# A change to a kernel

A Trainium2 kernel in raw Bass. Each change is traced through the code before it is run; then its result is given, and at the end why.

## The inputs

From the reference program:

~~~python
D_MODEL = 1024
BATCH = 1
SEQ = 256
DEPTH = 2
CHUNK = 64
HEAD_DIM = 64
N_Q_HEADS = D_MODEL // HEAD_DIM
GQA_GROUP = 8
N_KV_HEADS = N_Q_HEADS // GQA_GROUP
WINDOW = 128
WIN_CHUNKS = WINDOW // CHUNK
ROPE_THETA = 10000.0
CONV_CHANNELS = D_MODEL
CONV_WIDTH = 31
D_FF = 2816
FFN_CONV_WIDTH = 3
EPS = 1e-5
NEG_INF = -1e30
ATTN_W = N_Q_HEADS * HEAD_DIM
KV_W = N_KV_HEADS * HEAD_DIM
IN_PROJ = ATTN_W + 2 * KV_W + 2 * CONV_CHANNELS + 2 * D_MODEL
SPLITS = (ATTN_W, ATTN_W + KV_W, ATTN_W + 2 * KV_W, ATTN_W + 2 * KV_W + 2 * CONV_CHANNELS)
kernel_name = 'hybrid_swa_sink_conformer_conv_convffn'
_drawn_inputs = setup_inputs
def setup_inputs(seed: int = 0) -> dict:
    key = jax.random.key(seed)
    ks = jax.random.split(key, 20)
    f32 = jnp.float32
    def nrm(k, shape, scale):
        return jax.random.normal(k, shape, f32) * scale
    x = jax.random.normal(ks[0], (BATCH, SEQ, D_MODEL), f32)
    stream_offset = jax.random.randint(ks[1], (BATCH,), 0, 64, dtype=jnp.int32) * CHUNK
    positions = stream_offset[:, None] + jnp.arange(SEQ, dtype=jnp.int32)[None, :]
    return {
        'x': x,
        'positions': positions,
        'attn_norm_g': 1.0 + nrm(ks[2], (DEPTH, D_MODEL), 0.02),
        'w_in': nrm(ks[3], (DEPTH, D_MODEL, IN_PROJ), D_MODEL ** -0.5),
        'attn_sinks': nrm(ks[4], (DEPTH, N_Q_HEADS), 0.5),
        'w_attn_o': nrm(ks[5], (DEPTH, ATTN_W, D_MODEL), ATTN_W ** -0.5),
        'conv_dw_w': nrm(ks[6], (DEPTH, CONV_WIDTH, CONV_CHANNELS), CONV_WIDTH ** -0.5),
        'conv_dw_b': nrm(ks[7], (DEPTH, CONV_CHANNELS), 0.02),
        'conv_ln_g': 1.0 + nrm(ks[8], (DEPTH, CONV_CHANNELS), 0.02),
        'conv_ln_b': nrm(ks[9], (DEPTH, CONV_CHANNELS), 0.02),
        'w_conv_o': nrm(ks[10], (DEPTH, CONV_CHANNELS, D_MODEL), CONV_CHANNELS ** -0.5),
        'w_out': nrm(ks[11], (DEPTH, D_MODEL, D_MODEL), D_MODEL ** -0.5),
        'ffn_norm_g': 1.0 + nrm(ks[12], (DEPTH, D_MODEL), 0.02),
        'w_ffn_up': nrm(ks[13], (DEPTH, D_MODEL, 2 * D_FF), D_MODEL ** -0.5),
        'ffn_dw_w': nrm(ks[14], (DEPTH, FFN_CONV_WIDTH, 2 * D_FF), FFN_CONV_WIDTH ** -0.5),
        'ffn_dw_b': nrm(ks[15], (DEPTH, 2 * D_FF), 0.02),
        'w_ffn_down': nrm(ks[16], (DEPTH, D_FF, D_MODEL), D_FF ** -0.5),
        'final_norm_g': 1.0 + nrm(ks[17], (D_MODEL,), 0.02),
    }
def setup_inputs(seed=0):
    import zlib
    import numpy as np
    out = dict(_drawn_inputs(seed))
    spreads = {}
    factors = {'attn_norm_g': 4.548,
     'attn_sinks': 8.0,
     'conv_dw_b': 2.673,
     'conv_ln_g': 4.945,
     'conv_ln_b': 5.633,
     'ffn_norm_g': 2.891,
     'ffn_dw_b': 2.8,
     'final_norm_g': 2.871}
    for name, (base, spread) in spreads.items():
        noise = np.random.default_rng([zlib.crc32(name.encode()), seed]).standard_normal(out[name].shape)
        drawn = base * np.exp(spread * noise) if base else spread * noise
        out[name] = __import__('jax').numpy.asarray(drawn.astype(out[name].dtype))
    for name, factor in factors.items():
        out[name] = (out[name] * factor).astype(out[name].dtype)
    return out
~~~

## The kernel

This version passes the check below. Parts that the changes do not touch are left out, as marked.

~~~python
import concourse.bass as bass
from concourse import mybir
from contextlib import ExitStack
DEPTH, D_MODEL, SEQ = 2, 1024, 256
CHUNK, HEAD_DIM, N_HEADS, N_KV = 64, 64, 16, 2
CONV_WIDTH, D_FF = 31, 2816
THETA, EPS = 10000.0, 1e-5
P = 128
NT = D_MODEL // P
T = SEQ
FT = D_FF // P
N_CHUNKS = SEQ // CHUNK
N_PAIRS = N_HEADS // 2
GROUPS = N_CHUNKS * N_KV
GROUP_PAIRS = N_PAIRS // N_KV
BLOCKS = 16
UNIT = BLOCKS * P
RING = 3
U_GLU, U_KV, U_Q, U_GATE = 0, 8, 9, 13
U_AO, U_CO, U_OUT, U_FFN = 21, 25, 29, 33
FFN_STEPS = FT // 2
UNITS = U_FFN + 3 * FFN_STEPS
AHEAD = 2
USES = UNITS // RING
PA_G, PA_CB, PA_LG, PA_LB, PA_FG = 0, 8, 16, 24, 32
PA_CW = 40
PA_SINK = PA_CW + NT * CONV_WIDTH
PA_FW = PA_SINK + N_PAIRS
NPAR = PA_FW + 2 * FT * 4
C_FREQ, C_EPS, C_HALFPI, C_SWAP, C_ID = 0, 1, 2, 4, 132
NCONST = 260
TAPS = CONV_WIDTH
CONV_STEPS = TAPS * NT // 2
ROUNDING = 1.5 * 2.0 ** 23
PI_BELOW = 3.1415925
ANGLE_SCALES = (2 ** 20, 2 ** 10, 1)
TABLE_STEPS = 4 + 5 * len(ANGLE_SCALES)
# ... lines 38 to 40 left out
    for _ in range(2):
# ... lines 42 to 45 left out
def hybrid_encoder(nc, x_in, pos_in, const_in, par_in, gf_in, w_in, y_out):
    f32, f32r, i32 = mybir.dt.float32, mybir.dt.float32r, mybir.dt.int32
    ALU, ACT, AX = mybir.AluOpType, mybir.ActivationFunctionType, mybir.AxisListType
    ctx = ExitStack()
    with ctx:
        def sb(name, shape, dt=f32):
            return ctx.enter_context(nc.sbuf_tensor(name, shape, dt))
        def pb(name):
            return ctx.enter_context(nc.psum_tensor(name, [P, 2, T], f32))
        def sem(name):
            return ctx.enter_context(nc.semaphore(name))
        raw = [sb(f"raw{s}", [P, UNIT]) for s in range(RING)]
        whi = [sb(f"whi{s}", [P, UNIT], f32r) for s in range(RING)]
        wlo = [sb(f"wlo{s}", [P, UNIT], f32r) for s in range(RING)]
        x = sb("x", [P, NT, T])
        hh, hl = sb("hh", [P, NT, T], f32r), sb("hl", [P, NT, T], f32r)
        oh, ol = sb("oh", [P, NT, T], f32r), sb("ol", [P, NT, T], f32r)
        uh, ul = sb("uh", [P, NT, T], f32r), sb("ul", [P, NT, T], f32r)
        fh, fl = oh[:, 0:4, :], ol[:, 0:4, :]
        const = sb("const", [P, NCONST])
        ones = sb("ones", [P, P])
        par_all = sb("par_all", [P, DEPTH * NPAR])
        gf = sb("gf", [P, NT])
# ... lines 69 to 74 left out
        sq = qk[:, 0:2048].rearrange("p (n t) -> p n t", n=NT)
        h32 = qk[:, 2048:4096].rearrange("p (n t) -> p n t", n=NT)
# ... lines 77 to 83 left out
        less_top = sb("less_top", [P, GROUPS, GROUP_PAIRS, 2])
        mass = sb("mass", [P, GROUPS, GROUP_PAIRS, 2])
        whole, share = sb("whole", [P, GROUPS, GROUP_PAIRS]), sb("share", [P, GROUPS, GROUP_PAIRS])
        lnv, rstd, warm = sb("lnv", [P, T]), sb("rstd", [P, T]), sb("warm", [P, 1])
        qraw = [gate[:, 0, 4 + 2 * i:6 + 2 * i, :] for i in range(2)]
        rope_a = gate[:, 1, 4:6, :]
        up = gate[:, 0, 0:4, :].rearrange("p (a n) t -> p a n t", a=2)
        pos_i, turns = probs[0][:, 0:2, :].bitcast(i32), probsT[0][:, 2:4, :]
        ang, aabs = sb("ang", [P, 2, P])[:, :, :], sb("aabs", [P, 2, P])[:, :, :]
        pu = [pb(f"pu{s}") for s in range(RING)]
        ps = [pb(f"ps{i}") for i in range(2)]
        pt, po, pc = pb("pt"), pb("po"), pb("pc")
        down = [ps[0], ps[1], pt, pc]
        swish = [pt, pc]
        outputs = po[:, 0, :].rearrange("p (b t) -> p b t", b=GROUP_PAIRS)
        raw_in = [sem(f"raw_in{s}") for s in range(RING)]
        hi_ready = [sem(f"hi_ready{s}") for s in range(RING)]
        lo_ready = [sem(f"lo_ready{s}") for s in range(RING)]
        unit_done = [sem(f"unit_done{s}") for s in range(RING)]
        x_in_s = [sem(f"x_in{half}") for half in range(2)]
        c_in, pos_s, par_in_s = sem("const_in"), sem("pos_in"), sem("par_in")
        setup, table, act_table = sem("setup"), sem("table"), sem("act_table")
        par_ready, pad_zero = sem("par_ready"), sem("pad_zero")
        sq_ready, stat_done, ln_done, rstd_ready = sem("sq_ready"), sem("stat_done"), sem("ln_done"), sem("rstd_ready")
        h32_ready, hh_ready, hl_ready, x_ready = sem("h32_ready"), sem("hh_ready"), sem("hl_ready"), sem("x_ready")
# ... lines 109 to 113 left out
        xc_ready, t_ready, silu_ready, uh_ready, ul_ready = sem("xc_ready"), sem("t_ready"), sem("silu_ready"), sem("uh_ready"), sem("ul_ready")
# ... lines 115 to 117 left out
        y_ready, y_out_s = sem("y_ready"), sem("y_out")
        def uses(l, u):
            return l * USES + u // RING
        def finished(l, u):
            return uses(l, u) + 1
        def result_read(l, u):
            if u < U_KV:
                return u_ready, l * NT + u + 1
            if u < U_GATE:
# ... lines 127 to 134 left out
        block = ctx.enter_context(nc.Block())
        @block.sync
        def _(sp):
            for half in range(2):
                tiles = slice(NT // 2 * half, NT // 2 * half + NT // 2)
                sp.dma_start(x[:, tiles, :], x_in[:, tiles, :]).then_inc(x_in_s[half], 16)
            def load_unit(s, at):
                sp.dma_start(raw[s][:, :], w_in[at, :, :].rearrange("a p n -> p (a n)")).then_inc(raw_in[s], 16)
            for s in range(RING):
                load_unit(s, slice(s, s + 1))
            for r in range(1, DEPTH * USES):
                for s in range(RING):
                    sp.wait_ge(lo_ready[s], r)
                    load_unit(s, slice(r * RING + s, r * RING + s + 1))
            for half in range(2):
                sp.wait_ge(y_ready, NT // 2 * (half + 1))
                sp.dma_start(y_out[:, 4 * half:4 * half + 4, :], h32[:, 4 * half:4 * half + 4, :]).then_inc(y_out_s, 16)
            sp.wait_ge(y_out_s, 32)
        @block.gpsimd
        def _(pool):
            nc.gpsimd.memset(ones[:, :], 1.0 / D_MODEL).then_inc(setup, 1)
            nc.gpsimd.memset(upad[:, :, 0:CONV_WIDTH - 1], 0.0).then_inc(pad_zero, 1)
            def split_low(s, n):
                pool.wait_ge(hi_ready[s], n + 1)
                nc.gpsimd.tensor_tensor(wlo[s][:, :], raw[s][:, :], whi[s][:, :].bitcast(f32), ALU.subtract).then_inc(lo_ready[s], 1)
            for s in range(AHEAD):
                split_low(s, 0)
            for l in range(DEPTH):
                split_low(2, l * USES)
                for r in range(1, U_FFN // RING):
                    for s in range(RING):
                        split_low(s, l * USES + r)
# ... lines 167 to 171 left out
        @block.scalar
        def _(act):
            A = nc.scalar.activation
            act.dma_start(pos_i, pos_in.partition_broadcast(P)).then_inc(pos_s, 16)
            act.dma_start(const[:, :], const_in).then_inc(c_in, 16)
            act.dma_start(par_all[:, :], par_in).then_inc(par_in_s, 16)
            act.dma_start(gf[:, :], gf_in).then_inc(par_in_s, 16)
            def split_high(l, s, n):
                act.wait_ge(raw_in[s], (l * USES + n + 1) * 16)
                if l * USES + n > 0:
                    act.wait_ge(unit_done[s], l * USES + n)
                A(whi[s][:, :], raw[s][:, :], ACT.Copy).then_inc(hi_ready[s], 1)
            def next_high(l, u):
                if u + RING < UNITS:
                    split_high(l, (u + RING) % RING, (u + RING) // RING)
            def inverse_root(bank, stats, roots, out):
                A(warm[:, :], const[:, C_EPS:C_EPS + 1], ACT.Ln)
                act.wait_ge(stat_done, stats)
                A(lnv[:, :], bank, ACT.Ln, bias=const[:, C_EPS:C_EPS + 1]).then_inc(ln_done, 1)
                act.wait_ge(ln_done, roots)
                A(out, lnv[:, :], ACT.Exp, scale=-0.5).then_inc(rstd_ready, 1)
            def high_pair(high, ready, before, p, src):
                act.wait_ge(h32_ready, before + 2 * p + 2)
                A(high[:, 2 * p:2 * p + 2, :], src, ACT.Copy).then_inc(ready, 1)
            for p in range(NT // 2):
                act.wait_ge(x_in_s[p // 2], 16)
                A(sq[:, 2 * p:2 * p + 2, :], x[:, 2 * p:2 * p + 2, :], ACT.Square).then_inc(sq_ready, 1)
            act.wait_ge(c_in, 16)
            split_high(0, 0, 0)
            inverse_root(po[:, 0, :], 1, 1, po[:, 1, :])
            split_high(0, 1, 0)
            for l in range(DEPTH):
                par = par_all[:, l * NPAR:(l + 1) * NPAR]
                for p in range(NT // 2):
                    high_pair(hh, hh_ready, l * 2 * NT, p, down[p][:, :, :])
                split_high(l, 2, 0)
                for i in range(NT):
                    u = U_GLU + i
                    act.wait_ge(unit_done[u % RING], finished(l, u))
                    if i >= 2:
                        act.wait_ge(u_ready, l * NT + i - 1)
                    A(kvraw[:, i % 2, :], pu[u % RING][:, 1, :], ACT.Tanh, scale=0.5).then_inc(glu_tanh, 1)
                    if i == 2:
                        act.wait_ge(table, TABLE_STEPS)
                        A(sin[:, :], ang, ACT.Sin).then_inc(act_table, 1)
                        A(cos[:, :], aabs, ACT.Sin, scale=-1.0, bias=const[:, C_HALFPI:C_HALFPI + 1]).then_inc(act_table, 1)
# ... lines 218 to 280 left out
                    act.wait_ge(xc_ready, l * 4 + p + 1)
                    A(sq[:, 2 * p:2 * p + 2, :], cv[:, 2 * p:2 * p + 2, :], ACT.Square).then_inc(sq_ready, 1)
                next_high(l, U_AO + 2)
                inverse_root(ps[1][:, 0, :], l * 4 + 3, l * 3 + 2, ps[1][:, 1, :])
                for p in range(NT // 2):
                    act.wait_ge(t_ready, l * 4 + p + 1)
                    if p >= 2:
                        act.wait_ge(ul_ready, l * 8 + p - 1)
                    for t in (2 * p, 2 * p + 1):
                        last = A(swish[p % 2][:, t % 2, :], cv[:, t, :], ACT.Silu, scale=par[:, PA_LG + t:PA_LG + t + 1],
                                 bias=par[:, PA_LB + t:PA_LB + t + 1])
# ... lines 292 to 299 left out
                    A(sq[:, 2 * i:2 * i + 2, :], x[:, 2 * i:2 * i + 2, :], ACT.Square).then_inc(sq_ready, 1)
                    high_pair(uh, uh_ready, l * 2 * NT + NT, i, h32[:, 2 * i:2 * i + 2, :])
                    next_high(l, U_OUT + i)
                inverse_root(po[:, 0, :], l * 4 + 4, l * 3 + 3, rstd[:, :])
                def hidden_tile(k, ab, gcol, vcol, before=None, split=None):
                    act.wait_ge(up_ready, k + 1)
                    if before is not None:
# ... lines 307 to 337 left out
                if l < DEPTH - 1:
                    for s in range(AHEAD):
                        split_high(l, s, USES)
                for i in range(4):
                    act.wait_ge(x_ready, l * 8 + 4 + i + 1)
                    A(sq[:, 2 * i:2 * i + 2, :], x[:, 2 * i:2 * i + 2, :], ACT.Square).then_inc(sq_ready, 1)
                inverse_root(po[:, 0, :], l * 4 + 5, l * 3 + 4, po[:, 1, :])
        @block.vector
        def _(dve):
            V = nc.vector
            V.memset(vwin[CHUNK:P, 0, :], 0.0).then_inc(setup, 1)
            done = [0]
            def step(instruction):
                done[0] += 1
                instruction.then_inc(table, 1)
                dve.wait_ge(table, done[0])
            dve.wait_ge(pos_s, 16)
            dve.wait_ge(c_in, 16)
            step(V.tensor_copy(ang, pos_i))
            step(V.tensor_scalar(ang, ang, const[:, C_FREQ:C_FREQ + 1], None, ALU.mult))
            for scale in ANGLE_SCALES:
                parts = pi_parts(scale)
                step(V.tensor_scalar(turns, ang, 1.0 / sum(parts), ROUNDING, ALU.mult, ALU.add))
                step(V.tensor_scalar(turns, turns, -ROUNDING, None, ALU.add))
                for part in parts:
                    step(V.scalar_tensor_tensor(ang, turns, -part, ang, ALU.mult, ALU.add))
            step(V.tensor_scalar(ang, ang, PI_BELOW, -PI_BELOW, ALU.min, ALU.max))
            step(V.scalar_tensor_tensor(aabs, ang, -1.0, ang, ALU.mult, ALU.max))
            assert done[0] == TABLE_STEPS
            dve.wait_ge(par_in_s, 32)
            def normalise(l, gain, before, roots, hh_before):
                dve.wait_ge(rstd_ready, roots)
                def low(p):
                    dve.wait_ge(hh_ready, hh_before + p + 1)
                    V.tensor_tensor(hl[:, 2 * p:2 * p + 2, :], down[p][:, :, :],
                                    hh[:, 2 * p:2 * p + 2, :].bitcast(f32), ALU.subtract).then_inc(hl_ready, 1)
                for p in range(NT // 2):
                    for t in (2 * p, 2 * p + 1):
                        V.scalar_tensor_tensor(down[p][:, t % 2, :], x[:, t, :], gain[:, t:t + 1], po[:, 1, :],
                                               ALU.mult, ALU.mult).then_inc(h32_ready, 1)
                    if p:
                        low(p - 1)
                low(NT // 2 - 1)
            for l in range(DEPTH):
                par = par_all[:, l * NPAR:(l + 1) * NPAR]
                V.tensor_scalar(par[:, PA_CW:PA_CW + NT * CONV_WIDTH], par[:, PA_CW:PA_CW + NT * CONV_WIDTH], 0.5, None, ALU.mult).then_inc(par_ready, 1)
                for pairs in (top, less_top):
                    for g in range(N_KV):
                        sinks = par[:, PA_SINK + GROUP_PAIRS * g:PA_SINK + GROUP_PAIRS * (g + 1)]
                        V.tensor_copy(pairs[:, N_CHUNKS * g:N_CHUNKS * (g + 1), :, 1],
                                      sinks.unsqueeze(1).to_broadcast([P, N_CHUNKS, GROUP_PAIRS])).then_inc(par_ready, 1)
                normalise(l, par[:, PA_G:PA_G + NT], l * 2 * NT, l * 3 + 1, l * 8)
                dve.wait_ge(pad_zero, 1)
                dve.wait_ge(par_ready, l * 5 + 5)
                def glu(i):
# ... lines 393 to 428 left out
                        rows = slice(64 * odd, 64 * odd + 64)
                        split = [v[rows].rearrange("p n (c t) -> p n c t", c=N_CHUNKS) for v in (a, b)]
                        V.tensor_tensor(outs[odd], split[0], split[1], ALU.add).then_inc(rope_done, 1)
                dve.wait_ge(act_table, l * 2 + 2)
                dve.wait_ge(kv_raw, l + 1)
                rotate(0, pu[U_KV % RING][:, 0:1, :], 1, HEAD_DIM ** -0.5, [kr[:, g:g + 1, :].rearrange("p n (c t) -> p n c t", c=N_CHUNKS) for g in range(N_KV)])
                conv(42, 47)
# ... lines 436 to 495 left out
                for p in range(NT // 2):
                    dve.wait_ge(silu_ready, l * 4 + p + 1)
                    V.tensor_copy(uh[:, 2 * p:2 * p + 2, :], swish[p % 2][:, :, :]).then_inc(uh_ready, 1)
                    dve.wait_ge(uh_ready, l * 8 + p + 1)
                    V.tensor_tensor(ul[:, 2 * p:2 * p + 2, :], swish[p % 2][:, :, :], uh[:, 2 * p:2 * p + 2, :].bitcast(f32),
                                    ALU.subtract).then_inc(ul_ready, 1)
                merge_attention(3)
                dve.wait_ge(ul_ready, l * 8 + 4)
                for bank in down:
                    last = V.memset(bank[:, :, :], 0.0)
                last.then_inc(down_zero, 1)
# ... lines 507 to 515 left out
                    V.scalar_tensor_tensor(hl[:, 2 * i:2 * i + 2, :], y, 0.5, hh[:, 2 * i:2 * i + 2, :].bitcast(f32),
                                           ALU.mult, ALU.subtract).then_inc(hl_ready, 1)
                def split_low(s, n):
                    dve.wait_ge(hi_ready[s], l * USES + n + 1)
                    V.tensor_tensor(wlo[s][:, :], raw[s][:, :], whi[s][:, :].bitcast(f32), ALU.subtract).then_inc(lo_ready[s], 1)
                def input_low(p):
                    dve.wait_ge(uh_ready, l * 8 + 4 + p + 1)
                    V.tensor_tensor(ul[:, 2 * p:2 * p + 2, :], h32[:, 2 * p:2 * p + 2, :],
                                    uh[:, 2 * p:2 * p + 2, :].bitcast(f32), ALU.subtract).then_inc(ul_ready, 1)
                for i in range(4):
# ... lines 526 to 584 left out
                for i in range(4):
                    if i < 3:
                        dve.wait_ge(down_done, l * 3 + i + 1)
                    else:
                        dve.wait_ge(unit_done[2], l * USES + USES)
                    x2 = x[:, 2 * i:2 * i + 2, :]
                    V.tensor_tensor(x2, down[i][:, :, :], x2, ALU.add).then_inc(x_ready, 1)
            dve.wait_ge(rstd_ready, DEPTH * 3 + 1)
            for t in range(NT):
                V.scalar_tensor_tensor(h32[:, t, :], x[:, t, :], gf[:, t:t + 1], po[:, 1, :], ALU.mult, ALU.mult).then_inc(y_ready, 1)
        @block.tensor
        def _(pe):
            MM = nc.tensor.matmul
# ... lines 598 to 600 left out
                MM(out, whi[s][:, w], lo, start=False, stop=False, skip_group_check=accumulate)
                return MM(out, wlo[s][:, w], hi, start=False, stop=stop, skip_group_check=accumulate)
            def unit(s, uses_before, hi, lo, ready=None, between=None):
                pe.wait_ge(hi_ready[s], uses_before + 1)
                pe.wait_ge(lo_ready[s], uses_before + 1)
                for m in range(2):
                    if m == 1 and between is not None:
                        between()
# ... lines 609 to 613 left out
            def sum_pair(bank, src, p, sem, value):
                pe.wait_ge(sem, value)
                for t in (2 * p, 2 * p + 1):
                    last = MM(bank, ones[:, :], src[:, t, :], start=(t == 0), stop=(t == NT - 1), skip_group_check=True)
                if p == NT // 2 - 1:
                    last.then_inc(stat_done, 1)
                return last
            pe.wait_ge(setup, 2)
            for p in range(NT // 2):
                sum_pair(po[:, 0, :], sq, p, sq_ready, p + 1)
            pe.wait_ge(c_in, 16)
            swap, ident = const[:, C_SWAP:C_SWAP + P], const[:, C_ID:C_ID + P]
            for l in range(DEPTH):
                def standard(u, hi, lo, ready=None, between=None):
                    if u >= RING:
                        pe.wait_ge(*result_read(l, u - RING))
                    unit(u % RING, uses(l, u), hi, lo, ready, between)
                def parts_ready(high, high_before, low, low_before):
                    def ready(p):
                        pe.wait_ge(high, high_before + p + 1)
                        pe.wait_ge(low, low_before + p + 1)
                    return ready
# ... lines 636 to 674 left out
                def square_pair(p):
                    sum_pair(ps[1][:, 0, :], sq, p, sq_ready, l * 12 + 4 + p + 1)
                h_ready = parts_ready(hh_ready, l * 8, hl_ready, l * 8)
                for i in range(NT):
                    standard(U_GLU + i, hh, hl, h_ready if i == 0 else None)
                standard(U_KV, hh, hl)
                standard(U_Q, hh, hl)
                pe.wait_ge(kv_raw, l + 1)
# ... lines 683 to 716 left out
                for p in range(NT // 2):
                    square_pair(p)
                standard(U_AO + 3, oh, ol)
                u_parts = parts_ready(uh_ready, l * 8, ul_ready, l * 8)
                for i in range(4):
                    standard(U_CO + i, uh, ul, u_parts if i == 0 else None)
                merged = parts_ready(hh_ready, l * 8 + 4, hl_ready, l * 8 + 4)
                for i in range(4):
                    standard(U_OUT + i, hh, hl, merged if i == 0 else None)
                    if i >= 1:
                        sum_pair(po[:, 0, :], sq, i - 1, sq_ready, l * 12 + 8 + i)
                scaled = parts_ready(uh_ready, l * 8 + 4, ul_ready, l * 8 + 4)
                standard(U_FFN, uh, ul, scaled, lambda: sum_pair(po[:, 0, :], sq, 3, sq_ready, l * 12 + 12))
                pe.wait_ge(down_zero, l + 1)
                standard(U_FFN + 1, uh, ul)
# ... lines 732 to 739 left out
                def ffn_step(j, parity):
                    k = j * 2 + l * FT
                    n = l * USES + j
                    pe.wait_ge(up_ready, k - 1)
                    unit(2, n + 10, uh, ul)
                    pe.wait_ge(up_ready, k)
                    unit(0, n + 11, uh, ul)
                    pe.wait_ge(hi_ready[1], n + 12)
                    pe.wait_ge(lo_ready[1], n + 12)
                    down_unit(1, k - 2, 1 - parity)
                for r in range(FFN_STEPS // 2):
                    ffn_step(r * 2 + 1, 1)
                    ffn_step(r * 2 + 2, 0)
                pe.wait_ge(hi_ready[2], (l + 1) * USES)
                pe.wait_ge(lo_ready[2], (l + 1) * USES)
                pe.wait_ge(fh_ready, (l + 1) * FT)
                pe.wait_ge(fl_ready, (l + 1) * FT)
                for i in range(4):
# ... lines 758 to 763 left out
                        last.then_inc(unit_done[2], 1)
                    if i >= 2:
                        sum_pair(po[:, 0, :], sq, i - 2, sq_ready, l * 12 + 12 + i - 1)
                for p in (2, 3):
                    sum_pair(po[:, 0, :], sq, p, sq_ready, l * 12 + 12 + p + 1)
def kernel(**inputs):
    import numpy as np
    import concourse.bacc as bacc
    from concourse.bass_utils import run_bass_kernel_spmd
    a = {n: np.ascontiguousarray(v) for n, v in inputs.items()}
    def columns(v):
        v = v.reshape(v.shape[:-1] + (v.shape[-1] // P, P))
        return np.moveaxis(v, -1, 0)
# ... lines 777 to 780 left out
        for at, name in ((PA_G, "attn_norm_g"), (PA_CB, "conv_dw_b"), (PA_LG, "conv_ln_g"), (PA_LB, "conv_ln_b"), (PA_FG, "ffn_norm_g")):
# ... lines 782 to 787 left out
        w_in = a["w_in"][l].reshape(NT, P, -1, P)
# ... lines 789 to 797 left out
        down = a["w_ffn_down"][l].reshape(FFN_STEPS, 2, P, D_MODEL)
# ... lines 799 to 809 left out
    const = np.zeros((P, NCONST), np.float32)
    d = np.arange(P)
    const[:, C_FREQ] = THETA ** (-(d % 32) / 32.0)
    const[d ^ 32, C_SWAP + d] = np.where(d % 64 < 32, -1.0, 1.0)
    const[d, C_ID + d] = 1.0
    const[:, C_EPS], const[:, C_HALFPI] = EPS, np.pi / 2
    arrays = {
        "x_t": np.ascontiguousarray(columns(a["x"][0]).transpose(0, 2, 1)),
        "positions": a["positions"].reshape(1, SEQ) if a["positions"].dtype == np.int32 else a["positions"],
        "const": const,
# ... lines 820 to 824 left out
    args = [nc.dram_tensor("in_" + n, v.shape, mybir.dt.from_np(v.dtype), kind="ExternalInput").ap() for n, v in arrays.items()]
    out = nc.dram_tensor("out_y", (P, NT, SEQ), mybir.dt.float32, kind="ExternalOutput").ap()
# ... lines 827 to 831 left out
~~~

## The check

Each version is built for the chip and then run in the instruction-level simulator with its race detector on. The run must end, and the outputs must be finite and agree with the reference within bounds. A version can fail by a data race, a semaphore race, a deadlock, NaN or inf, wrong values, a read of memory that it has not written, or a refusal by the build. The simulator fills memory that was never written with NaN and refuses most reads of bytes that still belong to an earlier tile.

## Change 1, to the kernel above

~~~diff
--- before.py
+++ after.py
@@ -21,14 +21,16 @@
 FFN_STEPS = FT // 2
 UNITS = U_FFN + 3 * FFN_STEPS
 AHEAD = 2
+PIECES = 4
+PIECE = UNIT // PIECES
 USES = UNITS // RING
 PA_G, PA_CB, PA_LG, PA_LB, PA_FG = 0, 8, 16, 24, 32
 PA_CW = 40
 PA_SINK = PA_CW + NT * CONV_WIDTH
 PA_FW = PA_SINK + N_PAIRS
 NPAR = PA_FW + 2 * FT * 4
-C_FREQ, C_EPS, C_HALFPI, C_SWAP, C_ID = 0, 1, 2, 4, 132
-NCONST = 260
+C_FREQ, C_EPS, C_HALFPI, C_SWAP, C_ID, C_GAIN = 0, 1, 2, 4, 132, 260
+NCONST = 276
 TAPS = CONV_WIDTH
 CONV_STEPS = TAPS * NT // 2
 ROUNDING = 1.5 * 2.0 ** 23
@@ -84,7 +86,7 @@
         less_top = sb("less_top", [P, GROUPS, GROUP_PAIRS, 2])
         mass = sb("mass", [P, GROUPS, GROUP_PAIRS, 2])
         whole, share = sb("whole", [P, GROUPS, GROUP_PAIRS]), sb("share", [P, GROUPS, GROUP_PAIRS])
-        lnv, rstd, warm = sb("lnv", [P, T]), sb("rstd", [P, T]), sb("warm", [P, 1])
+        lnv, rstd = sb("lnv", [P, T]), sb("rstd", [P, T])
         qraw = [gate[:, 0, 4 + 2 * i:6 + 2 * i, :] for i in range(2)]
         rope_a = gate[:, 1, 4:6, :]
         up = gate[:, 0, 0:4, :].rearrange("p (a n) t -> p a n t", a=2)
@@ -97,11 +99,14 @@
         swish = [pt, pc]
         outputs = po[:, 0, :].rearrange("p (b t) -> p b t", b=GROUP_PAIRS)
         raw_in = [sem(f"raw_in{s}") for s in range(RING)]
+        piece_in = [[sem(f"piece_in{s}_{p}") for p in range(PIECES)] for s in range(RING)]
         hi_ready = [sem(f"hi_ready{s}") for s in range(RING)]
         lo_ready = [sem(f"lo_ready{s}") for s in range(RING)]
         unit_done = [sem(f"unit_done{s}") for s in range(RING)]
-        x_in_s = [sem(f"x_in{half}") for half in range(2)]
-        c_in, pos_s, par_in_s = sem("const_in"), sem("pos_in"), sem("par_in")
+        x_in_s = [sem(f"x_in{p}") for p in range(NT // 2)]
+        c_in, pos_s, gf_in_s = sem("const_in"), sem("pos_in"), sem("gf_in")
+        par_in_s = [sem(f"par_in{l}") for l in range(DEPTH)]
+        copied, x_kept, glu_scaled = sem("copied"), sem("x_kept"), sem("glu_scaled")
         setup, table, act_table = sem("setup"), sem("table"), sem("act_table")
         par_ready, pad_zero = sem("par_ready"), sem("pad_zero")
         sq_ready, stat_done, ln_done, rstd_ready = sem("sq_ready"), sem("stat_done"), sem("ln_done"), sem("rstd_ready")
@@ -120,6 +125,8 @@
             return l * USES + u // RING
         def finished(l, u):
             return uses(l, u) + 1
+        def split_count(n):
+            return n + PIECES
         def result_read(l, u):
             if u < U_KV:
                 return u_ready, l * NT + u + 1
@@ -135,32 +142,42 @@
         block = ctx.enter_context(nc.Block())
         @block.sync
         def _(sp):
-            for half in range(2):
-                tiles = slice(NT // 2 * half, NT // 2 * half + NT // 2)
-                sp.dma_start(x[:, tiles, :], x_in[:, tiles, :]).then_inc(x_in_s[half], 16)
             def load_unit(s, at):
                 sp.dma_start(raw[s][:, :], w_in[at, :, :].rearrange("a p n -> p (a n)")).then_inc(raw_in[s], 16)
-            for s in range(RING):
-                load_unit(s, slice(s, s + 1))
+            def load_piece(s, p):
+                at = slice(p * PIECE, (p + 1) * PIECE)
+                sp.dma_start(raw[s][:, at], w_in[s:s + 1, :, at].rearrange("a p n -> p (a n)")).then_inc(piece_in[s][p], 16)
+            for p in range(NT // 2):
+                sp.dma_start(x[:, 2 * p:2 * p + 2, :], x_in[:, 2 * p:2 * p + 2, :]).then_inc(x_in_s[p], 16)
+                load_piece(0, p)
+            for p in range(PIECES):
+                load_piece(1, p)
+            sp.dma_start(par_all[:, 0:NPAR], par_in[:, 0:NPAR]).then_inc(par_in_s[0], 16)
+            for p in range(PIECES):
+                load_piece(2, p)
             for r in range(1, DEPTH * USES):
                 for s in range(RING):
-                    sp.wait_ge(lo_ready[s], r)
+                    sp.wait_ge(lo_ready[s], split_count(r - 1))
                     load_unit(s, slice(r * RING + s, r * RING + s + 1))
-            for half in range(2):
-                sp.wait_ge(y_ready, NT // 2 * (half + 1))
-                sp.dma_start(y_out[:, 4 * half:4 * half + 4, :], h32[:, 4 * half:4 * half + 4, :]).then_inc(y_out_s, 16)
-            sp.wait_ge(y_out_s, 32)
+            for p in range(NT // 2):
+                sp.wait_ge(y_ready, 2 * p + 2)
+                sp.dma_start(y_out[:, 2 * p:2 * p + 2, :], h32[:, 2 * p:2 * p + 2, :]).then_inc(y_out_s, 16)
+            sp.wait_ge(y_out_s, 16 * (NT // 2))
         @block.gpsimd
         def _(pool):
             nc.gpsimd.memset(ones[:, :], 1.0 / D_MODEL).then_inc(setup, 1)
             nc.gpsimd.memset(upad[:, :, 0:CONV_WIDTH - 1], 0.0).then_inc(pad_zero, 1)
             def split_low(s, n):
-                pool.wait_ge(hi_ready[s], n + 1)
+                pool.wait_ge(hi_ready[s], split_count(n))
                 nc.gpsimd.tensor_tensor(wlo[s][:, :], raw[s][:, :], whi[s][:, :].bitcast(f32), ALU.subtract).then_inc(lo_ready[s], 1)
-            for s in range(AHEAD):
-                split_low(s, 0)
+            for s in range(RING):
+                for p in range(PIECES):
+                    at = slice(p * PIECE, (p + 1) * PIECE)
+                    pool.wait_ge(hi_ready[s], p + 1)
+                    nc.gpsimd.tensor_tensor(wlo[s][:, at], raw[s][:, at], whi[s][:, at].bitcast(f32), ALU.subtract).then_inc(lo_ready[s], 1)
             for l in range(DEPTH):
-                split_low(2, l * USES)
+                if l > 0:
+                    split_low(2, l * USES)
                 for r in range(1, U_FFN // RING):
                     for s in range(RING):
                         split_low(s, l * USES + r)
@@ -172,46 +189,66 @@
         @block.scalar
         def _(act):
             A = nc.scalar.activation
+            act.dma_start(const[:, :], const_in).then_inc(c_in, 16)
             act.dma_start(pos_i, pos_in.partition_broadcast(P)).then_inc(pos_s, 16)
-            act.dma_start(const[:, :], const_in).then_inc(c_in, 16)
-            act.dma_start(par_all[:, :], par_in).then_inc(par_in_s, 16)
-            act.dma_start(gf[:, :], gf_in).then_inc(par_in_s, 16)
             def split_high(l, s, n):
-                act.wait_ge(raw_in[s], (l * USES + n + 1) * 16)
-                if l * USES + n > 0:
-                    act.wait_ge(unit_done[s], l * USES + n)
+                act.wait_ge(raw_in[s], (l * USES + n) * 16)
+                act.wait_ge(unit_done[s], l * USES + n)
                 A(whi[s][:, :], raw[s][:, :], ACT.Copy).then_inc(hi_ready[s], 1)
             def next_high(l, u):
                 if u + RING < UNITS:
                     split_high(l, (u + RING) % RING, (u + RING) // RING)
+            def high_piece(s, p):
+                at = slice(p * PIECE, (p + 1) * PIECE)
+                act.wait_ge(piece_in[s][p], 16)
+                A(whi[s][:, at], raw[s][:, at], ACT.Copy).then_inc(hi_ready[s], 1)
+            def load_roots():
+                act.preload_act_table_set("natural_log_exp_and_others")
             def inverse_root(bank, stats, roots, out):
-                A(warm[:, :], const[:, C_EPS:C_EPS + 1], ACT.Ln)
                 act.wait_ge(stat_done, stats)
                 A(lnv[:, :], bank, ACT.Ln, bias=const[:, C_EPS:C_EPS + 1]).then_inc(ln_done, 1)
                 act.wait_ge(ln_done, roots)
                 A(out, lnv[:, :], ACT.Exp, scale=-0.5).then_inc(rstd_ready, 1)
+            def gained_high(l, p, src):
+                for t in (2 * p, 2 * p + 1):
+                    gain = const[:, C_GAIN + l * NT + t:C_GAIN + l * NT + t + 1]
+                    last = A(uh[:, t, :], src[:, t % 2, :], ACT.Copy, scale=gain)
+                last.then_inc(uh_ready, 1)
             def high_pair(high, ready, before, p, src):
                 act.wait_ge(h32_ready, before + 2 * p + 2)
                 A(high[:, 2 * p:2 * p + 2, :], src, ACT.Copy).then_inc(ready, 1)
+            load_roots()
+            act.wait_ge(c_in, 16)
             for p in range(NT // 2):
-                act.wait_ge(x_in_s[p // 2], 16)
+                act.wait_ge(x_in_s[p], 16)
+                gained_high(0, p, x[:, 2 * p:2 * p + 2, :])
+                high_piece(0, p)
                 A(sq[:, 2 * p:2 * p + 2, :], x[:, 2 * p:2 * p + 2, :], ACT.Square).then_inc(sq_ready, 1)
-            act.wait_ge(c_in, 16)
-            split_high(0, 0, 0)
-            inverse_root(po[:, 0, :], 1, 1, po[:, 1, :])
-            split_high(0, 1, 0)
+            high_piece(1, 0)
+            inverse_root(po[:, 0, :], 1, 1, rstd[:, :])
+            for p in range(1, PIECES):
+                high_piece(1, p)
+            act.dma_start(par_all[:, NPAR:2 * NPAR], par_in[:, NPAR:2 * NPAR]).then_inc(par_in_s[1], 16)
+            act.dma_start(gf[:, :], gf_in).then_inc(gf_in_s, 16)
             for l in range(DEPTH):
                 par = par_all[:, l * NPAR:(l + 1) * NPAR]
                 for p in range(NT // 2):
                     high_pair(hh, hh_ready, l * 2 * NT, p, down[p][:, :, :])
-                split_high(l, 2, 0)
+                if l == 0:
+                    for p in range(PIECES):
+                        high_piece(2, p)
+                else:
+                    split_high(l, 2, 0)
                 for i in range(NT):
                     u = U_GLU + i
-                    act.wait_ge(unit_done[u % RING], finished(l, u))
+                    if i == 0:
+                        act.wait_ge(glu_scaled, l + 1)
+                    else:
+                        act.wait_ge(unit_done[u % RING], finished(l, u))
                     if i >= 2:
                         act.wait_ge(u_ready, l * NT + i - 1)
                     A(kvraw[:, i % 2, :], pu[u % RING][:, 1, :], ACT.Tanh, scale=0.5).then_inc(glu_tanh, 1)
-                    if i == 2:
+                    if i == NT - 1 and l == 0:
                         act.wait_ge(table, TABLE_STEPS)
                         A(sin[:, :], ang, ACT.Sin).then_inc(act_table, 1)
                         A(cos[:, :], aabs, ACT.Sin, scale=-1.0, bias=const[:, C_HALFPI:C_HALFPI + 1]).then_inc(act_table, 1)
@@ -281,11 +318,12 @@
                     act.wait_ge(xc_ready, l * 4 + p + 1)
                     A(sq[:, 2 * p:2 * p + 2, :], cv[:, 2 * p:2 * p + 2, :], ACT.Square).then_inc(sq_ready, 1)
                 next_high(l, U_AO + 2)
+                load_roots()
                 inverse_root(ps[1][:, 0, :], l * 4 + 3, l * 3 + 2, ps[1][:, 1, :])
                 for p in range(NT // 2):
                     act.wait_ge(t_ready, l * 4 + p + 1)
                     if p >= 2:
-                        act.wait_ge(ul_ready, l * 8 + p - 1)
+                        act.wait_ge(ul_ready, l * 12 + 4 + p - 1)
                     for t in (2 * p, 2 * p + 1):
                         last = A(swish[p % 2][:, t % 2, :], cv[:, t, :], ACT.Silu, scale=par[:, PA_LG + t:PA_LG + t + 1],
                                  bias=par[:, PA_LB + t:PA_LB + t + 1])
@@ -300,6 +338,7 @@
                     A(sq[:, 2 * i:2 * i + 2, :], x[:, 2 * i:2 * i + 2, :], ACT.Square).then_inc(sq_ready, 1)
                     high_pair(uh, uh_ready, l * 2 * NT + NT, i, h32[:, 2 * i:2 * i + 2, :])
                     next_high(l, U_OUT + i)
+                load_roots()
                 inverse_root(po[:, 0, :], l * 4 + 4, l * 3 + 3, rstd[:, :])
                 def hidden_tile(k, ab, gcol, vcol, before=None, split=None):
                     act.wait_ge(up_ready, k + 1)
@@ -338,10 +377,16 @@
                 if l < DEPTH - 1:
                     for s in range(AHEAD):
                         split_high(l, s, USES)
+                load_roots()
                 for i in range(4):
                     act.wait_ge(x_ready, l * 8 + 4 + i + 1)
-                    A(sq[:, 2 * i:2 * i + 2, :], x[:, 2 * i:2 * i + 2, :], ACT.Square).then_inc(sq_ready, 1)
-                inverse_root(po[:, 0, :], l * 4 + 5, l * 3 + 4, po[:, 1, :])
+                    if l < DEPTH - 1:
+                        gained_high(l + 1, i, down[i][:, :, :])
+                    A(sq[:, 2 * i:2 * i + 2, :], down[i][:, :, :], ACT.Square).then_inc(sq_ready, 1)
+                if l < DEPTH - 1:
+                    for i in range(4):
+                        A(x[:, 2 * i:2 * i + 2, :], down[i][:, :, :], ACT.Copy).then_inc(x_kept, 1)
+                inverse_root(po[:, 0, :], l * 4 + 5, l * 3 + 4, rstd[:, :])
         @block.vector
         def _(dve):
             V = nc.vector
@@ -351,42 +396,64 @@
                 done[0] += 1
                 instruction.then_inc(table, 1)
                 dve.wait_ge(table, done[0])
-            dve.wait_ge(pos_s, 16)
-            dve.wait_ge(c_in, 16)
-            step(V.tensor_copy(ang, pos_i))
-            step(V.tensor_scalar(ang, ang, const[:, C_FREQ:C_FREQ + 1], None, ALU.mult))
-            for scale in ANGLE_SCALES:
+            def angle_reduced(scale):
                 parts = pi_parts(scale)
                 step(V.tensor_scalar(turns, ang, 1.0 / sum(parts), ROUNDING, ALU.mult, ALU.add))
                 step(V.tensor_scalar(turns, turns, -ROUNDING, None, ALU.add))
                 for part in parts:
                     step(V.scalar_tensor_tensor(ang, turns, -part, ang, ALU.mult, ALU.add))
-            step(V.tensor_scalar(ang, ang, PI_BELOW, -PI_BELOW, ALU.min, ALU.max))
-            step(V.scalar_tensor_tensor(aabs, ang, -1.0, ang, ALU.mult, ALU.max))
-            assert done[0] == TABLE_STEPS
-            dve.wait_ge(par_in_s, 32)
-            def normalise(l, gain, before, roots, hh_before):
-                dve.wait_ge(rstd_ready, roots)
+            def gained_low(l, p):
+                dve.wait_ge(uh_ready, l * 12 + p + 1)
+                for t in (2 * p, 2 * p + 1):
+                    gain = const[:, C_GAIN + l * NT + t:C_GAIN + l * NT + t + 1]
+                    last = V.scalar_tensor_tensor(ul[:, t, :], down[p][:, t % 2, :], gain, uh[:, t, :].bitcast(f32),
+                                                  ALU.mult, ALU.subtract)
+                last.then_inc(ul_ready, 1)
+            def normalise(l):
+                dve.wait_ge(rstd_ready, l * 3 + 1)
                 def low(p):
-                    dve.wait_ge(hh_ready, hh_before + p + 1)
+                    dve.wait_ge(hh_ready, l * 8 + p + 1)
                     V.tensor_tensor(hl[:, 2 * p:2 * p + 2, :], down[p][:, :, :],
                                     hh[:, 2 * p:2 * p + 2, :].bitcast(f32), ALU.subtract).then_inc(hl_ready, 1)
                 for p in range(NT // 2):
+                    if l > 0:
+                        dve.wait_ge(x_kept, (l - 1) * 4 + p + 1)
                     for t in (2 * p, 2 * p + 1):
-                        V.scalar_tensor_tensor(down[p][:, t % 2, :], x[:, t, :], gain[:, t:t + 1], po[:, 1, :],
+                        gain = const[:, C_GAIN + l * NT + t:C_GAIN + l * NT + t + 1]
+                        V.scalar_tensor_tensor(down[p][:, t % 2, :], down[p][:, t % 2, :], gain, rstd[:, :],
                                                ALU.mult, ALU.mult).then_inc(h32_ready, 1)
                     if p:
                         low(p - 1)
                 low(NT // 2 - 1)
+            dve.wait_ge(c_in, 16)
+            dve.wait_ge(pos_s, 16)
+            step(V.tensor_copy(ang, pos_i))
+            step(V.tensor_scalar(ang, ang, const[:, C_FREQ:C_FREQ + 1], None, ALU.mult))
+            angle_reduced(ANGLE_SCALES[0])
+            for p in range(NT // 2):
+                dve.wait_ge(x_in_s[p], 16)
+                V.tensor_copy(down[p][:, :, :], x[:, 2 * p:2 * p + 2, :]).then_inc(copied, 1)
+                dve.wait_ge(copied, p + 1)
+                gained_low(0, p)
+            angle_reduced(ANGLE_SCALES[1])
             for l in range(DEPTH):
                 par = par_all[:, l * NPAR:(l + 1) * NPAR]
+                normalise(l)
+                dve.wait_ge(unit_done[U_GLU % RING], finished(l, U_GLU))
+                V.tensor_tensor(pu[U_GLU % RING][:, :, :], pu[U_GLU % RING][:, :, :],
+                                rstd[:, :].unsqueeze(1).to_broadcast([P, 2, T]), ALU.mult).then_inc(glu_scaled, 1)
+                dve.wait_ge(par_in_s[l], 16)
                 V.tensor_scalar(par[:, PA_CW:PA_CW + NT * CONV_WIDTH], par[:, PA_CW:PA_CW + NT * CONV_WIDTH], 0.5, None, ALU.mult).then_inc(par_ready, 1)
                 for pairs in (top, less_top):
                     for g in range(N_KV):
                         sinks = par[:, PA_SINK + GROUP_PAIRS * g:PA_SINK + GROUP_PAIRS * (g + 1)]
                         V.tensor_copy(pairs[:, N_CHUNKS * g:N_CHUNKS * (g + 1), :, 1],
                                       sinks.unsqueeze(1).to_broadcast([P, N_CHUNKS, GROUP_PAIRS])).then_inc(par_ready, 1)
-                normalise(l, par[:, PA_G:PA_G + NT], l * 2 * NT, l * 3 + 1, l * 8)
+                if l == 0:
+                    angle_reduced(ANGLE_SCALES[2])
+                    step(V.tensor_scalar(ang, ang, PI_BELOW, -PI_BELOW, ALU.min, ALU.max))
+                    step(V.scalar_tensor_tensor(aabs, ang, -1.0, ang, ALU.mult, ALU.max))
+                    assert done[0] == TABLE_STEPS
                 dve.wait_ge(pad_zero, 1)
                 dve.wait_ge(par_ready, l * 5 + 5)
                 def glu(i):
@@ -429,7 +496,7 @@
                         rows = slice(64 * odd, 64 * odd + 64)
                         split = [v[rows].rearrange("p n (c t) -> p n c t", c=N_CHUNKS) for v in (a, b)]
                         V.tensor_tensor(outs[odd], split[0], split[1], ALU.add).then_inc(rope_done, 1)
-                dve.wait_ge(act_table, l * 2 + 2)
+                dve.wait_ge(act_table, 2)
                 dve.wait_ge(kv_raw, l + 1)
                 rotate(0, pu[U_KV % RING][:, 0:1, :], 1, HEAD_DIM ** -0.5, [kr[:, g:g + 1, :].rearrange("p n (c t) -> p n c t", c=N_CHUNKS) for g in range(N_KV)])
                 conv(42, 47)
@@ -496,11 +563,11 @@
                 for p in range(NT // 2):
                     dve.wait_ge(silu_ready, l * 4 + p + 1)
                     V.tensor_copy(uh[:, 2 * p:2 * p + 2, :], swish[p % 2][:, :, :]).then_inc(uh_ready, 1)
-                    dve.wait_ge(uh_ready, l * 8 + p + 1)
+                    dve.wait_ge(uh_ready, l * 12 + 4 + p + 1)
                     V.tensor_tensor(ul[:, 2 * p:2 * p + 2, :], swish[p % 2][:, :, :], uh[:, 2 * p:2 * p + 2, :].bitcast(f32),
                                     ALU.subtract).then_inc(ul_ready, 1)
                 merge_attention(3)
-                dve.wait_ge(ul_ready, l * 8 + 4)
+                dve.wait_ge(ul_ready, l * 12 + 8)
                 for bank in down:
                     last = V.memset(bank[:, :, :], 0.0)
                 last.then_inc(down_zero, 1)
@@ -516,10 +583,10 @@
                     V.scalar_tensor_tensor(hl[:, 2 * i:2 * i + 2, :], y, 0.5, hh[:, 2 * i:2 * i + 2, :].bitcast(f32),
                                            ALU.mult, ALU.subtract).then_inc(hl_ready, 1)
                 def split_low(s, n):
-                    dve.wait_ge(hi_ready[s], l * USES + n + 1)
+                    dve.wait_ge(hi_ready[s], split_count(l * USES + n))
                     V.tensor_tensor(wlo[s][:, :], raw[s][:, :], whi[s][:, :].bitcast(f32), ALU.subtract).then_inc(lo_ready[s], 1)
                 def input_low(p):
-                    dve.wait_ge(uh_ready, l * 8 + 4 + p + 1)
+                    dve.wait_ge(uh_ready, l * 12 + 8 + p + 1)
                     V.tensor_tensor(ul[:, 2 * p:2 * p + 2, :], h32[:, 2 * p:2 * p + 2, :],
                                     uh[:, 2 * p:2 * p + 2, :].bitcast(f32), ALU.subtract).then_inc(ul_ready, 1)
                 for i in range(4):
@@ -587,11 +654,15 @@
                         dve.wait_ge(down_done, l * 3 + i + 1)
                     else:
                         dve.wait_ge(unit_done[2], l * USES + USES)
-                    x2 = x[:, 2 * i:2 * i + 2, :]
-                    V.tensor_tensor(x2, down[i][:, :, :], x2, ALU.add).then_inc(x_ready, 1)
+                    V.tensor_tensor(down[i][:, :, :], down[i][:, :, :], x[:, 2 * i:2 * i + 2, :], ALU.add).then_inc(x_ready, 1)
+                    if l < DEPTH - 1 and i:
+                        gained_low(l + 1, i - 1)
+                if l < DEPTH - 1:
+                    gained_low(l + 1, 3)
             dve.wait_ge(rstd_ready, DEPTH * 3 + 1)
+            dve.wait_ge(gf_in_s, 16)
             for t in range(NT):
-                V.scalar_tensor_tensor(h32[:, t, :], x[:, t, :], gf[:, t:t + 1], po[:, 1, :], ALU.mult, ALU.mult).then_inc(y_ready, 1)
+                V.scalar_tensor_tensor(h32[:, t, :], down[t // 2][:, t % 2, :], gf[:, t:t + 1], rstd[:, :], ALU.mult, ALU.mult).then_inc(y_ready, 1)
         @block.tensor
         def _(pe):
             MM = nc.tensor.matmul
@@ -601,8 +672,8 @@
                 MM(out, whi[s][:, w], lo, start=False, stop=False, skip_group_check=accumulate)
                 return MM(out, wlo[s][:, w], hi, start=False, stop=stop, skip_group_check=accumulate)
             def unit(s, uses_before, hi, lo, ready=None, between=None):
-                pe.wait_ge(hi_ready[s], uses_before + 1)
-                pe.wait_ge(lo_ready[s], uses_before + 1)
+                pe.wait_ge(hi_ready[s], split_count(uses_before))
+                pe.wait_ge(lo_ready[s], split_count(uses_before))
                 for m in range(2):
                     if m == 1 and between is not None:
                         between()
@@ -619,8 +690,21 @@
                     last.then_inc(stat_done, 1)
                 return last
             pe.wait_ge(setup, 2)
-            for p in range(NT // 2):
-                sum_pair(po[:, 0, :], sq, p, sq_ready, p + 1)
+            def first_unit(l, sums):
+                s = U_GLU % RING
+                for p in range(NT // 2):
+                    pieces = split_count(l * USES) if l else p + 1
+                    pe.wait_ge(hi_ready[s], pieces)
+                    pe.wait_ge(lo_ready[s], pieces)
+                    pe.wait_ge(uh_ready, l * 12 + p + 1)
+                    pe.wait_ge(ul_ready, l * 12 + p + 1)
+                    for k in (2 * p, 2 * p + 1):
+                        for m in range(2):
+                            last = product(pu[s][:, m, :], s, 2 * k + m, uh[:, k, :], ul[:, k, :], k == 0 and m == 0, k == NT - 1, True)
+                    if p == NT // 2 - 1:
+                        last.then_inc(unit_done[s], 1)
+                    for q in sums[p]:
+                        sum_pair(po[:, 0, :], sq, q, sq_ready, l * 12 + q + 1)
             pe.wait_ge(c_in, 16)
             swap, ident = const[:, C_SWAP:C_SWAP + P], const[:, C_ID:C_ID + P]
             for l in range(DEPTH):
@@ -675,8 +759,9 @@
                 def square_pair(p):
                     sum_pair(ps[1][:, 0, :], sq, p, sq_ready, l * 12 + 4 + p + 1)
                 h_ready = parts_ready(hh_ready, l * 8, hl_ready, l * 8)
-                for i in range(NT):
-                    standard(U_GLU + i, hh, hl, h_ready if i == 0 else None)
+                first_unit(l, ((0,), (1,), (2,), (3,)) if l == 0 else ((2,), (3,), (), ()))
+                for i in range(1, NT):
+                    standard(U_GLU + i, hh, hl, h_ready if i == 1 else None)
                 standard(U_KV, hh, hl)
                 standard(U_Q, hh, hl)
                 pe.wait_ge(kv_raw, l + 1)
@@ -717,7 +802,7 @@
                 for p in range(NT // 2):
                     square_pair(p)
                 standard(U_AO + 3, oh, ol)
-                u_parts = parts_ready(uh_ready, l * 8, ul_ready, l * 8)
+                u_parts = parts_ready(uh_ready, l * 12 + 4, ul_ready, l * 12 + 4)
                 for i in range(4):
                     standard(U_CO + i, uh, ul, u_parts if i == 0 else None)
                 merged = parts_ready(hh_ready, l * 8 + 4, hl_ready, l * 8 + 4)
@@ -725,7 +810,7 @@
                     standard(U_OUT + i, hh, hl, merged if i == 0 else None)
                     if i >= 1:
                         sum_pair(po[:, 0, :], sq, i - 1, sq_ready, l * 12 + 8 + i)
-                scaled = parts_ready(uh_ready, l * 8 + 4, ul_ready, l * 8 + 4)
+                scaled = parts_ready(uh_ready, l * 12 + 8, ul_ready, l * 12 + 8)
                 standard(U_FFN, uh, ul, scaled, lambda: sum_pair(po[:, 0, :], sq, 3, sq_ready, l * 12 + 12))
                 pe.wait_ge(down_zero, l + 1)
                 standard(U_FFN + 1, uh, ul)
@@ -744,14 +829,14 @@
                     unit(2, n + 10, uh, ul)
                     pe.wait_ge(up_ready, k)
                     unit(0, n + 11, uh, ul)
-                    pe.wait_ge(hi_ready[1], n + 12)
-                    pe.wait_ge(lo_ready[1], n + 12)
+                    pe.wait_ge(hi_ready[1], split_count(n + 11))
+                    pe.wait_ge(lo_ready[1], split_count(n + 11))
                     down_unit(1, k - 2, 1 - parity)
                 for r in range(FFN_STEPS // 2):
                     ffn_step(r * 2 + 1, 1)
                     ffn_step(r * 2 + 2, 0)
-                pe.wait_ge(hi_ready[2], (l + 1) * USES)
-                pe.wait_ge(lo_ready[2], (l + 1) * USES)
+                pe.wait_ge(hi_ready[2], split_count((l + 1) * USES - 1))
+                pe.wait_ge(lo_ready[2], split_count((l + 1) * USES - 1))
                 pe.wait_ge(fh_ready, (l + 1) * FT)
                 pe.wait_ge(fl_ready, (l + 1) * FT)
                 for i in range(4):
@@ -764,8 +849,9 @@
                         last.then_inc(unit_done[2], 1)
                     if i >= 2:
                         sum_pair(po[:, 0, :], sq, i - 2, sq_ready, l * 12 + 12 + i - 1)
-                for p in (2, 3):
-                    sum_pair(po[:, 0, :], sq, p, sq_ready, l * 12 + 12 + p + 1)
+                if l == DEPTH - 1:
+                    for p in (2, 3):
+                        sum_pair(po[:, 0, :], sq, p, sq_ready, l * 12 + 12 + p + 1)
 def kernel(**inputs):
     import numpy as np
     import concourse.bacc as bacc
@@ -813,6 +899,7 @@
     const[d ^ 32, C_SWAP + d] = np.where(d % 64 < 32, -1.0, 1.0)
     const[d, C_ID + d] = 1.0
     const[:, C_EPS], const[:, C_HALFPI] = EPS, np.pi / 2
+    const[:, C_GAIN:] = columns(a["attn_norm_g"]).reshape(P, -1)
     arrays = {
         "x_t": np.ascontiguousarray(columns(a["x"][0]).transpose(0, 2, 1)),
         "positions": a["positions"].reshape(1, SEQ) if a["positions"].dtype == np.int32 else a["positions"],
~~~

### Trace

1. Hunks in order:
- Constants: `PIECES = 4`, `PIECE = 512`; `const` grows from 260 to 276 columns.
- `warm` goes. New semaphores are `piece_in`, four `x_in`, `gf_in`, `par_in` per layer, `copied`, `x_kept` and `glu_scaled`. `split_count(n) = n + 4`.
- sync: x pairs, weight pieces and parameters load separately; the output goes in four DMAs.
- gpsimd: first low splits by piece.
- scalar: `high_piece`, `gained_high`, `load_roots`; roots go to `rstd`; `sin`/`cos` are computed once; residual squares come from `down`; x is copied back.
- vector: range reduction is spread out; `gained_low`; in-place `normalise`; unit 0 scaled by `rstd`; residual sum left in `down`.
- tensor: `first_unit`; thresholds renumbered; the last two square sums move into the next layer.
- host: `attn_norm_g` fills `const[:, C_GAIN:]`.

2. Weight counts. UNITS = 33 + 33 = 66, USES = 22. Use 0 of a slot makes four `hi_ready` and four `lo_ready` increments; each later use makes one. Use 0 is complete at 4, use 1 at 5, use 22 at 26, use 43 at 47. `split_count` gives exactly these. Sync reloads for r=1 at `lo_ready` 4, when all pieces have been read. `raw_in` now counts only loads from use 1, so `(l * USES + n) * 16` is 16 at n=1 and 352 at layer 1's use 0. The counts agree.

3. Does the start deadlock? ACT per pair waits x, makes `uh`, piece p of slot 0, then the square. Pool takes pieces of slot 0 in order. DVE copies x, waits `copied`, then waits `uh_ready` p+1. PE waits one count more of each per pair, then sums the square. `stat_done` reaches 1 after p=3, and only `high_piece(1, 0)` lies before the root on ACT. Slot 2's pieces follow the `hh` work, which needs `rstd_ready` but no slot 2 data. No cycle.

4. `first_unit` arithmetic. `pu[0]` is [128,2,256] fp32, 2 KiB per partition: one bank. Only k=0,m=0 has start true. The Trainium skill's PSUM page says a first matmul clears the bits of the whole bank over its quadrants, so m=1 starting without it overwrites, and both halves then accumulate. Blocks `2 * k + m` for k = 2p, 2p+1 are 4p to 4p+3, exactly one 512-column piece. `product` and the host packing are partly left out, so the block order cannot be confirmed.

5. Value of unit 0. `uh + ul` is x times gain without the root; DVE then multiplies both halves by `rstd`, a factor per token, which commutes with the contraction. ACT's first Tanh waits `glu_scaled`, l+1. The operand pair is one PSUM tensor and one SBUF broadcast, legal for VectorE. The in-place `normalise` likewise reads `down` from PSUM and `rstd` from SBUF, as does the final output.

6. `uh_ready` and `ul_ready`: 4 gained, 4 conv, 4 FFN input, so 12 per layer. Waits begin at 12l, 12l+4 and 12l+8. Layer 1's gained parts are 13 to 16, made at the end of layer 0. ACT's silu bound at p=2 is 12l+5, the first conv `ul`. Printed waits match.

7. Could `gained_high(1, i)` overwrite `uh` while FFN matmuls read it? It waits `x_ready` 5+i; that add waits `down_done` or the last `unit_done[2]`. PE places the up units before the final down loop, and the tensor page says matmuls complete in program order. The exact `down_done` increments are left out.

8. Squares across layers. At the end of layer 0 PE sums pairs 0 and 1 at `sq_ready` 13 and 14. Layer 1's `first_unit` sums q=2 and 3 at 15 and 16, giving `stat_done` 5 = l*4+5 for l=0. The last layer sums all four itself. Complete.

9. x and `down`. The residual add reads x and writes `down[i]`. ACT copies x back only after the fourth `x_ready`, so every add has read x. `normalise(1)` waits `x_kept` p+1 before writing `down[p]`; that copy is ACT's last read of the old value. `gained_low` after the DVE add has its read ordered through `x_ready`, ACT and `uh_ready`.

10. Is there a bank conflict there? After `gained_high(1, i)` raises `uh_ready`, ACT runs Square on `down[i]` while DVE may run `gained_low(1, i)` on the same bank, certainly possible for i=3. No line orders these two. Both only read, so data cannot change under an ordinary memory order. The PSUM page warns that ACT and DVE reads of one bank and quadrant at once collide on silicon, so this remains a real hazard; whether the check flags a read against a read is not shown.

11. `rstd` reuse. Root 1 is read by `normalise` and the scaling; the FFN root comes far behind `glu_scaled`. The next layer's root waits squares made after all residual adds, behind earlier DVE work. Ordered on the printed lines.

12. RoPE table. Step count is still 4 + 15, asserted. `sin`/`cos` are made at i=7 of layer 0 and consumed after `act_table` 2; DVE finishes the table before any `glu`, so ACT's wait is met. Layer 1 reuses them. The declarations of `sin` and `cos` are left out, so whether another tile overlays them is unseen.

13. Operands. `C_GAIN:276` receives [128,2,8] reshaped to 16 columns, matching `l * NT + t`. All uses follow `c_in`. `par_in_s[l]` precedes DVE's use of each half; `gf_in_s` precedes the final read. The output wait is 64 = 4 × 16. `preload_act_table_set` is a new call whose signature is not printed.

14. Weighing: every printed count, write order and operand closes. The riskiest new access is `down` being shared at the layer boundary; its overwrite is closed by `dve.wait_ge(x_kept, (l - 1) * 4 + p + 1)`. The unordered read pair of step 10 is the main doubt, followed by the unseen table buffers. The forecast is a pass, with a data race as the likeliest alternative.

Verdict before the run: it passes the check (chance of passing: 66 in 100).

### Result

The version failed with a data race.

~~~text
PsumBankConflict: PSUM bank conflict (core 0): DVE READ(ps0) and the earlier Activation READ(ps0) both use PSUM bank 3, partitions 0-31, and nothing orders them: the earlier instruction is Activation instruction #332 and engine DVE is only synchronized with Activation instructions through #331.
Prior Instruction I-1208 : ACT Activation out=[dt.float32@qk_set:[[4096, 128], [1, 512]]] in=[dt.float32@ps0_set:[[512, 128], [1, 512]], 0, 1, 0] func=ActivationFunctionType.Square  update:S[sq_ready]++1
Current Instruction I-3093 : DVE TensorScalarPtr wait:S[uh_ready]>=13 out=[dt.float32r@ul_set:[[2048, 128], [1, 256]]] in=[dt.float32@ps0_set:[[512, 128], [1, 256]], dt.float32@const_set+268:[[276, 128], [1, 1]], dt.float32@uh_set:[[2048, 128], [1, 256]]] op0=AluOpType.mult reverse0=False op1=AluOpType.subtract reverse1=False apply_transpose=False is_tensor_scalar_addr=False is_scalar_tensor_tensor=True is_tensor_tensor_scan=False negate_second_output=False 
~~~

## Trying a fix

Step 10 found it: Activation instruction #332 is the `Square` of `ps0`, and `uh_ready` 13 covers only #331, its predecessor. `Square` must precede that signal. The same slip follows: the `x_kept` copies of `down[2]` and `down[3]` are unordered against `gained_low`, so they need `ul_ready`.

~~~diff
--- before.py
+++ after.py
@@ -381,9 +381,10 @@
                 for i in range(4):
                     act.wait_ge(x_ready, l * 8 + 4 + i + 1)
+                    A(sq[:, 2 * i:2 * i + 2, :], down[i][:, :, :], ACT.Square).then_inc(sq_ready, 1)
                     if l < DEPTH - 1:
                         gained_high(l + 1, i, down[i][:, :, :])
-                    A(sq[:, 2 * i:2 * i + 2, :], down[i][:, :, :], ACT.Square).then_inc(sq_ready, 1)
                 if l < DEPTH - 1:
                     for i in range(4):
+                        act.wait_ge(ul_ready, (l + 1) * 12 + i + 1)
                         A(x[:, 2 * i:2 * i + 2, :], down[i][:, :, :], ACT.Copy).then_inc(x_kept, 1)
                 inverse_root(po[:, 0, :], l * 4 + 5, l * 3 + 4, rstd[:, :])
~~~

`uh_ready` 13 to 16 now follow both ACT reads of each bank, and `ul_ready` 13 to 16 precede the copies. DVE needs only `uh_ready` for those low parts, already raised before the copy loop, so the new wait closes no cycle. No count changes. The remaining risk is a fault later in layer 1, which the first conflict hid, perhaps one that rests on left-out lines. A pass is more likely than not. Chance of passing: 82 in 100.

The patched version passed the check.

The run confirms that the reported conflict is gone; the patched version was not run on a chip. The patch cures the fault and gives up overlap of the Square with `gained_low`. "must precede that signal" is too strong: DVE could instead wait for the Square's `sq_ready`. The new `ul_ready` wait adds order only for i=2 and i=3, and no run tested it alone.

## Why change 1 failed

A wait orders an engine behind another only through the instruction that raised the awaited count, and two engines' reads of one PSUM bank and quadrant need that order as well. The PSUM page states the rule, reads against reads included. Before the change these squares came from `x` in SBUF.

The page measured ScalarE and VectorE reads colliding on trn2 with wrong data. A chip would be harmed whenever the reads overlap, likely at i=3, where no wait on PE stands between `gained_low(1, 2)` and `gained_low(1, 3)` and only `uh_ready` holds DVE back (not run).

The trace in hindsight. Step 10 found the pair and called it a real hazard on silicon, but gave it too little weight: "Both only read, so data cannot change under an ordinary memory order". The PSUM page it cites says colliding readers mostly get wrong data.

Step 9 ordered `gained_low` after the add but never set it against the `ACT.Copy` into `x`. Step 14 kept step 10's read pair as its main doubt yet forecast a pass, and its "every printed count, write order and operand closes" left the second read pair out. The patched version has neither unordered pair.

To carry over. When a change lets two engines access one PSUM bank and quadrant, at the same bytes or not, list each engine's reads and writes there. For each pair, check that one engine waits for a count raised by the other's access or by something ordered after it (here `sq_ready` was raised by the Square, but DVE waited on `uh_ready`). Two reads count as such a pair too.
